# A change to a kernel

A Trainium2 kernel in Tile. Each change is traced through the code before it is run; then its result is given, and at the end why.

## The inputs

From the reference program:

~~~python
D_MODEL = 1024
BATCH = 1
SEQ = 256
DEPTH = 2
MEM_LEN = 256
N_BRANCHES = 4
MIX_WIDTH = D_MODEL // N_BRANCHES
HEAD_DIM = 64
MIX_HEADS = MIX_WIDTH // HEAD_DIM
NSA_CMP_LEN = 32
NSA_CMP_STRIDE = 16
NSA_SLC_LEN = 64
NSA_TOP_N = 8
NSA_WINDOW = 512
Q_BLOCK = 128
FORCE_BONUS = 1e4
N_BUCKETS = 32
MAX_DISTANCE = 128
RET_CHUNK = 128
ROPE_BASE = 10000.0
RET_NORM_EPS = 1e-5
RWKV_DECAY_LORA = 32
RWKV_AAA_LORA = 32
RWKV_GATE_LORA = 64
RWKV_GN_EPS = 64e-5
RWKV_SIZES = (MIX_WIDTH, MIX_WIDTH, MIX_WIDTH, RWKV_DECAY_LORA, RWKV_AAA_LORA, RWKV_GATE_LORA)
RWKV_COLS = sum(RWKV_SIZES)
CONV_WIDTH = 3
XA_HEADS = 4
XA_HEAD_DIM = D_MODEL // XA_HEADS
D_FF = 4 * D_MODEL
IN_SIZES = (MIX_WIDTH, 6 * HEAD_DIM, 3 * MIX_HEADS, 4 * MIX_WIDTH, RWKV_COLS, 3 * MIX_WIDTH, N_BRANCHES * D_MODEL)
IN_COLS = sum(IN_SIZES)
RMS_EPS = 1e-6
NEG_INF = -1e30
kernel_name = 'hybrid_nsa_retention_rwkv7_shortconv_block'
~~~

The reference program's inputs, by name, type and shape:

~~~text
x: float32 [1, 256, 1024]
mem: float32 [1, 256, 1024]
ln_mix_pre: float32 [2, 1024]
w_in: float32 [2, 1024, 7436]
nsa_cmp_w: float32 [2, 2, 32, 64, 64]
nsa_cmp_pe: float32 [2, 32, 64]
rel_bias: float32 [32, 4]
ret_norm_g: float32 [2, 256]
rwkv_mu: float32 [2, 896]
rwkv_w0: float32 [2, 256]
rwkv_w2: float32 [2, 32, 256]
rwkv_a0: float32 [2, 256]
rwkv_a2: float32 [2, 32, 256]
rwkv_g2: float32 [2, 64, 256]
rwkv_k_k: float32 [2, 256]
rwkv_k_a: float32 [2, 256]
rwkv_r_k: float32 [2, 256]
rwkv_ln_g: float32 [2, 256]
rwkv_ln_b: float32 [2, 256]
conv_w: float32 [2, 3, 256]
w_branch: float32 [2, 4, 256, 1024]
w_mix_out: float32 [2, 1024, 1024]
ln_mix_post: float32 [2, 1024]
ln_xa_pre: float32 [2, 1024]
ln_mem: float32 [2, 1024]
xa_wq: float32 [2, 1024, 1024]
xa_wkv: float32 [2, 1024, 2048]
xa_wo: float32 [2, 1024, 1024]
ln_xa_post: float32 [2, 1024]
ln_mlp_pre: float32 [2, 1024]
mlp_w1: float32 [2, 1024, 4096]
mlp_w2: float32 [2, 4096, 1024]
ln_mlp_post: float32 [2, 1024]
~~~

## The kernel

This version passes the check below. Parts that the changes do not touch are left out, as marked.

~~~python
import math
from contextlib import contextmanager
import numpy as np
import concourse.bass as bass
import concourse.tile as tile
from concourse import mybir
from concourse.masks import make_identity
F32 = mybir.dt.float32
F32R = mybir.dt.float32r
BF16 = mybir.dt.bfloat16
AF = mybir.ActivationFunctionType
OP = mybir.AluOpType
# ... lines 13 to 15 left out
D = 1024
# ... lines 17 to 21 left out
RMS_EPS = 1e-6
# ... lines 23 to 215 left out
        self.ops = []
# ... lines 217 to 308 left out
        self.ops = []
        self.rank = 9
        self.mains = []
        self.after = None
    def add(self, eng, cost, outs, ins, emit, cols=0.0):
# ... lines 314 to 517 left out
class Prog:
# ... lines 519 to 553 left out
    def ts(self, out, a, s1, s2=None, op0=OP.mult, op1=None, pool=False):
        e = self.nc.gpsimd if pool else self.nc.vector
        kw = {} if op1 is None else {"op1": op1}
        f = lambda: e.tensor_scalar(real(out), real(a), real(s1), real(s2), op0=op0, **kw)
        if pool:
            return self.s.add("POOL", 0.7 + self.free(out) / 800, [out], [a, s1, s2], f)
        return self.dve((0.13 if isinstance(s1, V) else 0.07) + self.free(out) / 1900, out, [a, s1, s2], f)
# ... lines 561 to 570 left out
    def rpow(self, out, a):
        n = a.shape[-1]
        f = lambda: self.nc.gpsimd.tensor_tensor(real(out), real(a), real(self.mhalf[:, :n]), OP.pow)
        return self.s.add("POOL", 0.35 + 0.2 * n, [out], [a], f)
# ... lines 575 to 645 left out
    def small(self, n):
        return self.tile([128, n], "s")
# ... lines 648 to 656 left out
    def pow_rstd(self, out, ss, mul, eps):
        t = self.small(ss.shape[-1])
        self.ts(t, ss, mul, eps, OP.mult, OP.add, pool=True)
        self.rpow(out, t)
# ... lines 661 to 699 left out
                    self.mm3(banks[t][:, :n], hh[:, k, s], hl[:, k, s], hi[:, cs], lo[:, cs], k == 0, k == 7)
    def setup(self):
        self.pct = self.keep([128, DEPTH, NPC], "pct")
        self.warm_up()
        xr = self.x.rearrange("o (t p) d -> p (o t) d", p=128)
        self.xt = [self.keep([128, D], "x%d" % t) for t in range(2)]
        for t in range(2):
            for c, eng in enumerate((self.nc.sync, self.nc.scalar)):
                cs = slice(512 * c, 512 * c + 512)
                self.dma(self.xt[t][:, cs], xr[:, t, cs], eng=eng)
        self.dma(self.pct, self.pc)
        self.ident = self.keep([128, 128], "ident")
        self.s.add("POOL", 0.5, [self.ident], [], lambda: make_identity(self.nc, real(self.ident)))
        self.mhalf = self.keep([128, 8], "mhalf")
        self.junk = self.keep([128, 512], "junk", BF16)
        self.junk.t.sink = True
        self.memset(self.mhalf, -0.5)
    def warm_up(self):
        z = self.tile([128, 512], "g1", BF16)
        self.dve(0.2, z, [], lambda: self.nc.vector.memset(real(z), 0.0))
        p = self.bank("C")
        for _ in range(WARM_UP):
            self.pe(512 / 2400, p, [z], lambda: self.nc.tensor.matmul(real(p), real(z[:, :128]), real(z),
                                                                      start=True, stop=True), 512)
    def setup2(self):
        ck = self.keep([128, NCKEEP], "ck")
        self.dma(ck, self.cst[:, :NCKEEP])
        self.c = {k: ck[:, o:o + w] for k, (o, w) in COFF.items() if k not in LATER}
        self.c["ident"] = self.ident
        self.der = self.keep([128, DEPTH, 13], "der")
        for l in range(DEPTH):
            self.ts(self.der[:, l, 0:7], self.pcol(l, "mu", 7), -1.0, 1.0, OP.mult, OP.add)
            self.ts(self.der[:, l, 7:9], self.pcol(l, "a0", 2), 0.5)
            self.ts(self.der[:, l, 9:11], self.pcol(l, "ka", 2), 0.5)
            self.ts(self.der[:, l, 11:13], self.pcol(l, "ka", 2), -0.5, 1.0, OP.mult, OP.add)
    def pcol(self, l, name, n=1, i=0):
        o = PC[name] + i
        return self.pct[:, l, o:o + n]
    def bias_tables(self):
        oh = self.tile([128, 512], "g2")
        o0 = COFF["ohr"][0]
        self.dma(oh[:33], self.cst[:33, o0:o0 + 512])
        rel = self.small(4)
        self.memset(rel[32:33], NEG)
        self.dma(rel[:32], self.relb)
        p = self.bank("C")
        self.mm(p[:H], rel[:33], oh[:33])
        fr = self.tile([128, 512], "g2")
        self.act(fr[:H], p[:H])
        row, self.scr = self.dram([H, 512], "row"), self.dram([128, H * 512], "scr")
        self.dma(row, fr[:H])
        def rows():
            a = real(row)
            return bass.AP(tensor=a.tensor, offset=a.offset, ap=[[0, 128], [1, H * 512]])
        self.dma(self.scr, rows, ins=[row])
        self.bias()
        self.Gc = self.keep([128, H, 16], "Gc")
        self.memset(self.Gc, NEG)
        self.vcopy(self.Gc[:, :, 0:7], self.G[:, :, 159:T:16])
    def bias(self):
        def src():
            a = real(self.scr)
            return bass.AP(tensor=a.tensor, offset=a.offset + 127, ap=[[H * 512 - 1, 128], [512, H], [1, T]])
        self.G = self.tile([128, H, T], "g4")
        self.dma(self.G, src, ins=[self.scr])
    def bcast_row(self, l, name, tag="g4"):
        g = self.tile([128, D], tag)
        i = l * len(ROWS) + ROWS.index(name)
        src = bass.AP(tensor=self.rows.tensor, offset=self.rows.offset + i * D, ap=[[0, 128], [1, D]])
        self.dma(g, src)
        return g
    def r256_row(self, l, i):
        g = self.tile([128, T], "g1")
        src = bass.AP(tensor=self.r256.tensor, offset=self.r256.offset + (l * 3 + i) * T, ap=[[0, 128], [1, T]])
        self.dma(g, src)
        return g
    def sumsq(self, src_list):
        acc = self.small(2)
        for i, s in enumerate(src_list):
            j = self.junk
# ... lines 780 to 788 stand in the diff
    def to_hT(self, t, k, n, src, hT, scale=None):
        hh, hl = hT
        p = self.bank("C", (128, n, 128))
        for j in range(n):
            if scale is None:
                self.tr(p[:, j], src[:, j * 128:(j + 1) * 128])
            else:
                self.mm(p[:, j], src[:, j * 128:(j + 1) * 128], scale)
        s = slice(t * 128, t * 128 + 128)
        self.split(hh[:, k:k + n, s], hl[:, k:k + n, s], p)
    def new_hT(self, still=False):
        hT = self.tile([128, 8, T], "g8", F32R), self.tile([128, 8, T], "g8", F32R)
        if not still:
            for t in hT:
                t.t.likes = range(4)
        return hT
    def pre(self, t, g, hT, normed, out):
        x = self.xt[t]
        xg = self.tile([128, D], "g4")
        scale = None
        if normed:
            for s in (slice(0, 512), slice(512, 1024)):
                self.tt(xg[:, s], x[:, s], g[:, s], OP.mult)
            scale = self.tile([128, 128], "g1")
            self.ts(scale, self.ident, self.rstd(self.sumsq([x[:, :512], x[:, 512:]])))
            for q in range(2):
                self.to_hT_half(t, q, xg[:, 512 * q:512 * q + 512], hT, scale)
            return
        for k, n in PIECES:
            s = slice(128 * k, 128 * (k + n))
            self.x_new(t, s)
            self.tt(xg[:, s], x[:, s], g[:, s], OP.mult)
            self.to_hT(t, k, n, xg[:, s], hT)
        old = self.rank(3)
        if normed is False:
            out[t] = self.rstd(self.sumsq([x[:, :512], x[:, 512:]]))
        else:
            ss = self.sumsq([x[:, :512], x[:, 512:]])
            v, e = self.small(1), self.small(1)
            self.ts(v, ss[:, 0:1], ss[:, 1:2], RMS_EPS, OP.add, OP.add, pool=True)
            self.ts(e, v, v, D * RMS_EPS, OP.mult, OP.mult, pool=True)
            out[t] = e
        self.rank(old)
    def pre_first(self, hT):
        dg = []
        for t, x in enumerate(self.xt):
            if t == 0:
                acc = self.sumsq([x[:, :512], x[:, 512:]])
            else:
                acc = self.small(2)
                sq = self.tile([128, 512], "g2")
                self.stt(sq, x[:, :512], 1.0 / D, x[:, :512], OP.mult, OP.mult)
                self.red(acc[:, 0:1], sq, OP.add)
                j = self.junk
                self.act(j, x[:, 512:], AF.Square, scale=D ** -0.5, accum=acc[:, 1:2])
            dg.append(self.tile([128, 128], "g1"))
            self.ts(dg[-1], self.ident, self.rstd(acc))
        ps = [self.bank("A", (128, 2, T)) for _ in range(4)]
        for t in range(2):
            for q, p in enumerate(ps):
                for k in range(2):
                    i = 128 * (2 * q + k)
                    self.mm(p[:, k, 128 * t:128 * t + 128], self.xt[t][:, i:i + 128], dg[t])
        for q, p in enumerate(ps):
            for k in range(2):
                self.split(hT[0][:, 2 * q + k], hT[1][:, 2 * q + k], p[:, k], self.pcol(0, "g_pre", 1, 2 * q + k))
    def post_bank(self, st, i, bank, g, cs=None):
        if not st:
            st.extend((self.small(4), self.tile([128, D], "g4")))
        acc, yg = st
        cs = cs or slice(512 * i, 512 * i + 512)
        j = self.junk[:, :cs.stop - cs.start]
        self.act(j, bank, AF.Square, accum=acc[:, i:i + 1])
# ... lines 862 to 871 stand in the diff
            cs = slice(512 * i, 512 * i + 512)
            op = self.x_new(t, cs)
            if after is not None:
                self.s.dep(op, after, -9.0)
            if out is not None:
                self.dma(out[:, cs], self.xt[t][:, cs])
    def x_new(self, t, cs):
        yg, rr = self.step
        x = self.xt[t]
        return self.stt(x[:, cs], yg[:, cs], rr, x[:, cs], OP.mult, OP.add)
    def boundary(self, t, st, eps, gpre, hT, normed, rs):
        if normed:
            self.post(t, st, eps)
        else:
            self.step = st[1], self.post_scale(st, eps)
        self.pre(t, gpre, hT, normed, rs)
    def at(self, rank, f, *args):
        old = self.rank(rank)
        f(*args)
        self.rank(old)
    def wide(self, l, names, act, gpost, done):
        banks = [[self.bank("A") for _ in range(2)] for _ in range(2)]
        ah, al = act
        for half in range(2):
            ks = range(4 * half, 4 * half + 4)
            us = []
            for t in range(2):
                s = slice(t * 128, t * 128 + 128)
                st = []
                order = [(k, c) for k in ks for c in range(2)]
                if half:
                    order = [(k, c) for c in range(2) for k in ks]
                for k, c in order:
                    j = k - 4 * half
                    if len(us) == j:
                        us.append(self.unit(l, names[k]))
                    cs = slice(512 * c, 512 * c + 512)
                    self.mm3(banks[t][c], ah[:, k, s], al[:, k, s], us[j][0][:, cs], us[j][1][:, cs], k == 0, k == 7)
                    if k == 7:
                        self.at(-1, self.post_bank, st, c, banks[t][c], gpost)
                if half:
                    done(t, st)
    def rwkv_proj(self, l, hT):
        g2 = lambda: self.tile([128, 2, T], "g2")
        zr, zk, zv = g2(), g2(), g2()
        zl = self.tile([128, T], "g1")
        dst = {0: zr[:, 0], 1: zr[:, 1], 2: zk[:, 0], 3: zk[:, 1], 4: zv[:, 0], 5: zv[:, 1], 6: zl}
        for i in RWKV_ORDER:
            p = self.bank("A")[:, :T]
            self.ftile(l, ("rwkv", i), hT, p)
            d = dst[i]
            self.act(d, p, scale=self.der[:, l, i:i + 1])
            self.stt(d[:, 1:], p[:, :T - 1], self.pcol(l, "mu", 1, i), d[:, 1:], OP.mult, OP.add)
        self.at(1, self.rwkv, l, zr, zk, zv, zl)
    def rwkv(self, l, zr, zk, zv, zl):
        c = self.c
        B = lambda *a: self.bank("B", *a)
        g2 = lambda: self.tile([128, 2, T], "g2")
        der, pcol = self.der, self.pcol
        lor = self.tile([128, 3, T], "g4")
        self.dma(lor, self.lora[l])
        w2x, a2, gg = (lor[:, i] for i in range(3))
        tw = self.tile([128, T], "g1")
        self.memset(tw, 1.0)
        self.act(tw[0:32], zl[0:32], AF.Tanh)
        sgl = self.tile([128, T], "g1")
        self.act(sgl, zl, AF.Tanh, scale=0.5)
        self.ts(sgl, sgl, 1.0, None, OP.add, pool=True)
        p, pg = B((128, 2, T)), B((128, 2, T))
        with self.together():
            for t in range(2):
                for r, to, a, b in ((HALVES[0], p, tw, w2x), (HALVES[1], pg, sgl, gg)):
                    self.mm(to[:, t], a[r, t * 128:t * 128 + 128], b[r])
        gt = g2()
        self.act(gt, pg, scale=0.5)
        dw = g2()
        self.act(dw, p, AF.Tanh, scale=0.5)
        self.ts(dw, dw, 1.0, None, OP.add)
        p = B((128, 2, T))
        for a in range(2):
# ... lines 952 to 982 left out
        ih = self.small(8)
        for s, p in enumerate(ps):
            self.ts(ih[:, s::2], p.rearrange("p a t -> p (a t)"), 1e-24, 2.0, OP.max, OP.mult)
# ... lines 986 to 1071 left out
        indr = self.small(4)
        for a in range(2):
            self.ts(indr[:, 2 * a:2 * a + 2], c["head2"], pcol(l, "rk", 1, a), pool=True)
# ... lines 1075 to 1097 left out
        def side():
# ... lines 1099 to 1119 left out
            bon = self.small(8)
# ... lines 1121 to 1238 left out
    def head_norm(self, o, y, eps):
        y8 = y.rearrange("p t (h k) -> p (t h) k", h=4)
        o8 = o.rearrange("p t (h k) -> p (t h) k", h=4)
        s = self.small(8)
        self.red(s, y8, OP.add)
        self.ts(s, s, 1.0 / 64)
# ... lines 1245 to 1247 left out
        v = self.small(8)
        self.red(v, sq, OP.add)
        r = self.small(8)
        self.pow_rstd(r, v, 1.0 / 64, eps)
# ... lines 1252 to 1276 left out
        pair = lambda: [self.tile([128, 2, T], "g2", F32R) for _ in range(2)]
# ... lines 1278 to 1298 left out
    def nsa_start(self, l):
# ... lines 1300 to 1310 left out
        self.ts(gates, gates, 0.5, 0.5, OP.mult, OP.add)
# ... lines 1312 to 1324 left out
        kcm = self.small(16)
# ... lines 1326 to 1337 left out
        for t in range(2):
            ts = slice(t * 128, t * 128 + 128)
# ... lines 1340 to 1351 left out
            mx, sm, w = self.small(4), self.small(4), self.small(4)
# ... lines 1353 to 1361 left out
            self.act(sT[:, ts], p)
# ... lines 1363 to 1366 left out
    def nsa_pair(self, a, gates, vcm, sc, out):
# ... lines 1368 to 1370 left out
        for po in (slice(0, 64), slice(64, 128)):
# ... lines 1372 to 1374 left out
            for t in range(2):
# ... lines 1376 to 1384 left out
                mx, sm, w = self.small(2), self.small(2), self.small(2)
# ... lines 1386 to 1390 left out
                for b in range(2):
                    self.ts(s[:, b], s[:, b], w[:, b:b + 1])
# ... lines 1393 to 1492 left out
    def mix(self, l, hT):
# ... lines 1494 to 1506 left out
        acc = self.tile([128, 2, D], "g8")
        def combine(mi, m, cc, t, zb, u):
# ... lines 1509 to 1516 left out
            d = acc[:, t, 512 * cc:512 * cc + 512]
# ... lines 1518 to 1524 left out
        def merge(t):
            for q in range(2):
                self.to_hT_half(t, q, acc[:, t, 512 * q:512 * q + 512], mT)
# ... lines 1528 to 1554 left out
        self.dump("merged", acc)
# ... lines 1556 to 1559 left out
        def done(t, st):
            self.at(-1, self.boundary, t, st, 4 * D * RMS_EPS, gpre, xT, False, self.rs)
# ... lines 1562 to 1627 left out
    def xattn(self, l):
# ... lines 1629 to 1632 left out
        for t in range(2):
            rs[t] = self.small(2)
            self.ts(rs[t][:, 0:1], rstd[t], 1.0 / 16, pool=True)
            self.ts(rs[t][:, 1:2], rstd[t], -1.0 / 16, pool=True)
        pTs = {}
        def soft(hp, t):
# ... lines 1639 to 1641 left out
            ts = slice(t * 128, t * 128 + 128)
            p = self.bank("B", (128, 2, T))
            for hh in range(2):
                for dt in range(2):
                    i = 2 * hh + dt
                    self.mm3(p[:, hh], q[0][:, i, ts], q[1][:, i, ts], KT[0][:, i], KT[1][:, i], dt == 0, dt == 1)
            mx, sm = self.small(2), self.small(2)
            self.red(mx, p, OP.max)
            self.ts(mx, mx, rs[t][:, 1:2])
# ... lines 1651 to 1654 left out
            for hh in range(2):
                self.ts(s[:, hh], s[:, hh], sm[:, hh:hh + 1])
# ... lines 1657 to 1660 left out
            self.split(*[v[:, :, :, ts] for v in pTs[hp]], pp)
# ... lines 1662 to 1697 left out
        def done(t, st):
            self.at(-1, self.boundary, t, st, D * RMS_EPS, gpre, hT, None, self.rs)
# ... lines 1700 to 1736 left out
        for ops, last in zip((ds, as_, bs), self.lastsplit):
            ops[0].deps.setdefault(last, -9.0)
        for ops in (ds, as_, bs):
# ... lines 1740 to 1746 left out
    def mlp(self, l):
# ... lines 1748 to 1782 left out
        def up_rows():
            us = []
            rs = [self.tile([128, 8, 128], "g4") for _ in range(2)]
            for t in range(2):
                ts = slice(128 * t, 128 * t + 128)
                zb = self.bank("A")
                for i in range(4):
                    if t == 0:
                        us.append(self.unit(l, ("w1t", 2 * i)))
                    for k in (2 * i, 2 * i + 1):
                        cs = slice(512 * (k % 2), 512 * (k % 2) + 512)
                        self.mm3(zb, hT[0][:, k, ts], hT[1][:, k, ts], us[i][0][:, cs], us[i][1][:, cs], k == 0, k == 7)
# ... lines 1795 to 1829 left out
        def end(t, after=None):
# ... lines 1831 to 1871 left out
        else:
# ... lines 1873 to 1876 left out
            first = self.small(1)
# ... lines 1878 to 1969 left out
~~~

## The check

Each version is built for the chip and then run in the instruction-level simulator with its race detector on. The run must end, and the outputs must be finite and agree with the reference within bounds. A version can fail by a data race, a semaphore race, a deadlock, NaN or inf, wrong values, a read of memory that it has not written, or a refusal by the build. The simulator fills memory that was never written with NaN and refuses most reads of bytes that still belong to an earlier tile. Tile gives a tile its slot at its first write; tiles of one tag take their slots in the order in which the code first writes them, while other ready work may be reordered; a deadlock over slots is found when the kernel is built.

## Change 1, to the kernel above

~~~diff
--- before.py
+++ after.py
@@ -780,9 +780,11 @@
             self.act(j, s, AF.Square, scale=D ** -0.5, accum=acc[:, i:i + 1])
         return acc
     def rstd(self, acc):
+        return self.rsum(acc[:, 0:1], acc[:, 1:2], RMS_EPS)
+    def rsum(self, a, b, eps):
         v, r = self.small(1), self.small(1)
-        self.ts(v, acc[:, 0:1], acc[:, 1:2], RMS_EPS, OP.add, OP.add, pool=True)
-        self.rpow(r, v)
+        self.ts(v, a, eps, None, OP.add, pool=True)
+        self.ts(r, b, v, -0.5, OP.add, OP.pow, pool=True)
         return r
     def to_hT_half(self, t, q, src, hT, scale=None):
         self.to_hT(t, 4 * q, 4, src, hT, scale)
@@ -862,10 +864,7 @@
         self.stt(yg[:, cs], bank, 32.0, g[:, cs], OP.mult, OP.mult)
     def post_scale(self, st, eps):
         a, b = st[0] if isinstance(st[0], tuple) else (st[0][:, 0:1], st[0][:, 1:2])
-        v, rr = self.small(1), self.small(1)
-        self.ts(v, a, b, eps, OP.add, OP.add, pool=True)
-        self.rpow(rr, v)
-        return rr
+        return self.rsum(a, b, eps)
     def post(self, t, st, eps, out=None, after=None):
         self.step = st[1], self.post_scale(st, eps)
         for i in range(2):
~~~

### Trace

1. The diff in order.
   - Hunk 1a: `rstd(acc)` now only calls `rsum(acc[:, 0:1], acc[:, 1:2], RMS_EPS)`.
   - Hunk 1b: the new `rsum` takes two `[128, 1]` tiles of tag "s", `v` and `r`. The two Pool instructions change from `v = (a + b) + eps`, `r = v pow mhalf` to `v = a + eps`, `r = (b + v) pow -0.5`.
   - Hunk 2: `post_scale` gives its body up for `rsum(a, b, eps)`. No PSUM bank, DRAM tensor or written semaphore is named.

2. Arguments of the first call: `self.ts(v, a, eps, None, OP.add, pool=True)` against `def ts(self, out, a, s1, s2=None, op0=OP.mult, op1=None, pool=False)`. This gives s1 = eps, s2 = None, op0 = add, op1 = None. With op1 None, `kw` is empty, and the builder receives `real(None)`. Is that form already legal? `self.ts(sgl, sgl, 1.0, None, OP.add, pool=True)` issues exactly it on Pool, with a float scalar. Closed by that line.

3. Arguments of the second call: `self.ts(r, b, v, -0.5, OP.add, OP.pow, pool=True)`. Here s1 = v, a `[128, 1]` pointer, s2 = the immediate -0.5, op0 = add, op1 = pow. The removed line had the same mixture, pointer `acc[:, 1:2]` and immediate `RMS_EPS`, in one Pool `tensor_scalar`. Only the second operation is new. All of a, b, v and r are fp32 columns in SBUF, apart from the tuple case in step 6.

4. Is pow legal as op1 of a Pool `tensor_scalar`? The passing code runs `self.nc.gpsimd.tensor_tensor(..., OP.pow)` in `rpow`, so the engine evaluates pow with the exponent in a tile. For the immediate form no printed line is a witness, and the Trainium skill does not say which operations each instruction form accepts. This remains a build risk, with nothing printed that refuses it.

5. Values by hand. For `rstd`, each Square uses `scale=D ** -0.5`, so the accumulators hold x²/1024 sums. With a = 0.5, b = 0.5 and eps 1e-6, v = 0.500001, b + v = 1.000001, and r is about 0.9999995. The old order gives the same sum to within a rounding. Operand order is stream first: (b + v), then raised to -0.5, and not -0.5 raised to the sum; `rpow` likewise puts the base first. For an all-zero pair the base is eps, positive. No NaN arises from a negative base, since both are sums of squares. In `post_scale`, eps is `4 * D * RMS_EPS` or `D * RMS_EPS`, or the tile question below.

6. May `eps` be a tile? In `pre`, `out[t] = e` makes a computed tile for the mlp end, and the lines that use it are left out. Formerly a tile eps went in as s2 and b as s1, two pointers. Now a tile eps is s1 of the first call and v is the s1 of the second, so each has at most one pointer. `ins=[a, s1, s2]` carries either. The tuple branch supplies a and b from left-out lines; both were already Pool inputs, so neither can be in PSUM.

7. Who writes before each read? `acc[:, i:i + 1]` is written by the Square activations for i = 0 and 1, or by `self.red` and the activation in `pre_first` for t = 1. `v` now depends on column 0 only and may issue before column 1 exists. The second instruction lists b and v in its inputs, so it follows both. In `post_bank`, c = 0 fills column 0 and c = 1 column 1, again both ordered.

8. Pool to Pool through `v`: the skill's GPSIMD page warns that cores are not synchronised between instructions. Each core reads the same 16 partitions it wrote, and Tile tracks the read-after-write besides. No race follows.

9. Slots of tag "s". The count of tiles is unchanged, and the first writes remain v then r. Previously acc could be released after v's instruction; now acc, v and r overlap at the second. Could this close a cycle? r needs one more slot while acc is held, for one instruction. v may also be taken earlier and held until column 1 lands. The number of bufs is left out. The same tag serves `small(4)` three times at once, in `mx, sm, w`, plus rs and bon, so the ring is evidently more than three deep. A depth cycle cannot be shown.

10. `mhalf` loses two users but stays for `pow_rstd`; its memset in `setup` stays. No other name disappears: `rpow` is still called.

11. Weighing: arithmetic, initialisation and ordering hold. The riskiest new access is the Pool `tensor_scalar` with op1 pow and pointer `v`; its data order closes through `[a, s1, s2]`, while its legality rests on pow running on Pool in `rpow`. Slot pressure is a smaller doubt. The forecast is a pass.

Verdict before the run: it passes the check (chance of passing: 80 in 100).

### Result

The version was refused by the build.

~~~text
AssertionError: tensor_scalar on nc.gpsimd: op0=add and op1=pow must each be one of bypass, add, subtract, mult, max, min, is_equal, is_gt, is_ge, is_le, is_lt, the Pool engine's TENSOR_SCALAR op set (neuron-cc: NCC_IXCG966 "Instruction engine check failed (Pool)"; a bit-vector op pair is a Vector-engine-only form there, NCC_IBIR766). not_equal and the bit-vector ops run on nc.vector.tensor_scalar; divide, pow, mod and abs_max on neither engine's tensor_scalar
  line 192, in body: Prog(nc, tc, sb, ps, dr, wts, x, mem, memT, pc, rows, r256, cmpw, cmpe, relb, lora, cst, out, dbg).run()
  line 1912, in run: self.s.run()
  line 472, in run: op.emit()
  line 557, in <lambda>: f = lambda: e.tensor_scalar(real(out), real(a), real(s1), real(s2), op0=op0, **kw)
~~~

## Why change 1 failed

Another version passed the same check. Against the failing version:

~~~diff
--- before.py
+++ after.py
@@ -780,11 +780,9 @@
             self.act(j, s, AF.Square, scale=D ** -0.5, accum=acc[:, i:i + 1])
         return acc
     def rstd(self, acc):
-        return self.rsum(acc[:, 0:1], acc[:, 1:2], RMS_EPS)
-    def rsum(self, a, b, eps):
         v, r = self.small(1), self.small(1)
-        self.ts(v, a, eps, None, OP.add, pool=True)
-        self.ts(r, b, v, -0.5, OP.add, OP.pow, pool=True)
+        self.ts(v, acc[:, 0:1], acc[:, 1:2], RMS_EPS, OP.add, OP.add)
+        self.rpow(r, v)
         return r
     def to_hT_half(self, t, q, src, hT, scale=None):
         self.to_hT(t, 4 * q, 4, src, hT, scale)
@@ -864,7 +862,10 @@
         self.stt(yg[:, cs], bank, 32.0, g[:, cs], OP.mult, OP.mult)
     def post_scale(self, st, eps):
         a, b = st[0] if isinstance(st[0], tuple) else (st[0][:, 0:1], st[0][:, 1:2])
-        return self.rsum(a, b, eps)
+        v, rr = self.small(1), self.small(1)
+        self.ts(v, a, b, eps, OP.add, OP.add)
+        self.rpow(rr, v)
+        return rr
     def post(self, t, st, eps, out=None, after=None):
         self.step = st[1], self.post_scale(st, eps)
         for i in range(2):
~~~

The message names the rule: on `nc.gpsimd`, both operations of a `tensor_scalar` must come from a fixed set (bypass, add, subtract, mult, max, min and the five comparisons it lists). It adds that `pow` is accepted by neither engine's `tensor_scalar`.

The line that breaks it is `self.ts(r, b, v, -0.5, OP.add, OP.pow, pool=True)` in the new `rsum`. With `pool=True`, `ts` selects `self.nc.gpsimd`, sets `kw` to `{"op1": op1}` and defers the call in `f`. The scheduler's `op.emit()` then runs that lambda, and the builder asserts with exactly `op0=add and op1=pow`. The companion line `self.ts(v, a, eps, None, OP.add, pool=True)` uses only `add`, which is in the set.

The repair removes `rsum` and restores `self.rpow(r, v)` and `self.rpow(rr, v)`. These take the power through `gpsimd.tensor_tensor(..., OP.pow)` against the `mhalf` tile, a different instruction form that the build accepts. That cures the fault. The repair also drops `pool=True` from the two sums, so they go through `self.dve` to the Vector engine; the message does not require that, because `add` with `add` is legal on Pool and the original kernel passed so.

On a chip. The build refuses this version, so no program exists and nothing reaches a chip.

The trace in hindsight. Step 4 went wrong. It asked the right question, noted "For the immediate form no printed line is a witness", and then set the risk aside with "nothing printed that refuses it". Step 11 let the verdict rest on "pow running on Pool in `rpow`", which carried legality from `tensor_tensor` over to `tensor_scalar`, two different instructions.

The printed code held a hint, though no proof: `setup` keeps a `[128, 8]` tile `mhalf` filled with -0.5, `rpow` spends a separate instruction on it, and `pow_rstd` does `mult`, `add` in a `ts` and then calls `rpow`. None of the `ts` calls printed from the original kernel uses `pow`. A constant tile for a fixed exponent suggests that the scalar form was not available.

Step 9 counts `mx, sm, w` together with rs and bon as proof of a ring "more than three deep"; the printed lines show no such count, and several names do not prove simultaneous lifetimes. No run shows a slot fault.

To carry over. When a change folds an operation into a Pool `tensor_scalar`, check each of op0 and op1 against that instruction's own set; `pow` accepted by `tensor_tensor` on the same engine says nothing about it.
